# A change to a kernel

A Trainium2 kernel in Tile for eight cores. Each change is traced through the code before it is run; then its result is given, and at the end why.

## The inputs

From the reference program:

~~~python
D_MODEL = 1024
BATCH = 1
SEQ = 512
DEPTH = 2
HEAD_DIM = 64
NA_HEADS = 8
DIFF_HEADS = 4
GQA_Q_HEADS = 8
GQA_KV_HEADS = 2
BRANCH_WIDTH = 512
N_BRANCHES = 3
D_FF = 2816
GRID_W = 64
NA_WIN_ROWS = 8
NA_WIN_COLS = 16
WINDOW = 128
BLOCK = 128
T5_BUCKETS = 32
T5_MAX_DIST = 128
T5_HEADS = DIFF_HEADS + GQA_Q_HEADS
NEG_INF = -1e30
EPS = 1e-6
PROJ_SPLITS = (
    NA_HEADS * HEAD_DIM, NA_HEADS * HEAD_DIM, NA_HEADS * HEAD_DIM,
    DIFF_HEADS * 2 * HEAD_DIM, DIFF_HEADS * 2 * HEAD_DIM, DIFF_HEADS * 2 * HEAD_DIM,
    GQA_Q_HEADS * HEAD_DIM, GQA_KV_HEADS * HEAD_DIM, GQA_KV_HEADS * HEAD_DIM,
)
W_IN_COLS = sum(PROJ_SPLITS)
PROJ_OFFSETS = tuple(sum(PROJ_SPLITS[:i + 1]) for i in range(len(PROJ_SPLITS) - 1))
kernel_name = "hybrid_parallel_gated_encoder"
_drawn_inputs = setup_float32
def setup_float32(seed: int = 0) -> dict:
    key = jax.random.key(0)
    ks = jax.random.split(key, 16)
    def nrm(k, shape, scale):
        return jax.random.normal(k, shape, jnp.float32) * scale
    return {
        "x": nrm(ks[0], (BATCH, SEQ, D_MODEL), 1.0),
        "w_in": nrm(ks[1], (DEPTH, D_MODEL, W_IN_COLS), D_MODEL ** -0.5),
        "w_branch": nrm(ks[2], (DEPTH, N_BRANCHES, BRANCH_WIDTH, D_MODEL), BRANCH_WIDTH ** -0.5),
        "w_gate": nrm(ks[3], (DEPTH, D_MODEL, N_BRANCHES * D_MODEL), D_MODEL ** -0.5),
        "b_gate": nrm(ks[4], (DEPTH, N_BRANCHES * D_MODEL), 0.02),
        "w_o": nrm(ks[5], (DEPTH, D_MODEL, D_MODEL), D_MODEL ** -0.5),
        "norm_g": 1.0 + nrm(ks[6], (DEPTH, 3, D_MODEL), 0.02),
        "final_g": 1.0 + nrm(ks[7], (D_MODEL,), 0.02),
        "ffn_w_gate": nrm(ks[8], (DEPTH, 2, D_MODEL, D_FF), D_MODEL ** -0.5),
        "ffn_w_up": nrm(ks[9], (DEPTH, 2, D_MODEL, D_FF), D_MODEL ** -0.5),
        "ffn_w_down": nrm(ks[10], (DEPTH, 2, D_FF, D_MODEL), D_FF ** -0.5),
        "na_rpb": nrm(ks[11], (DEPTH, NA_HEADS, 2 * NA_WIN_ROWS - 1, 2 * NA_WIN_COLS - 1), 0.1),
        "diff_lambda": nrm(ks[12], (DEPTH, 4, HEAD_DIM), 0.1),
        "diff_subln_g": 1.0 + nrm(ks[13], (DEPTH, 2 * HEAD_DIM), 0.02),
        "gqa_sink": nrm(ks[14], (DEPTH, GQA_Q_HEADS), 0.5),
        "rel_bias_table": nrm(ks[15], (T5_BUCKETS, T5_HEADS), 0.1),
    }
def setup_float32(seed=0):
    import zlib
    import numpy as np
    out = dict(_drawn_inputs(seed))
    spreads = {}
    factors = {'b_gate': 8.0,
     'final_g': 2.855,
     'na_rpb': 6.242,
     'diff_lambda': 2.699,
     'diff_subln_g': 4.578,
     'gqa_sink': 8.0}
    for name, (base, spread) in spreads.items():
        noise = np.random.default_rng([zlib.crc32(name.encode()), seed]).standard_normal(out[name].shape)
        drawn = base * np.exp(spread * noise) if base else spread * noise
        out[name] = __import__('jax').numpy.asarray(drawn.astype(out[name].dtype))
    for name, factor in factors.items():
        out[name] = (out[name] * factor).astype(out[name].dtype)
    return out
def setup_inputs():
    return {k: jnp.asarray(v).astype(jnp.bfloat16) for k, v in setup_float32(0).items()}
~~~

## The kernel

This version passes the check below. Parts that the changes do not touch are left out, as marked.

~~~python
import math
import ml_dtypes
import numpy as np
from concourse import bass, mybir
BF = mybir.dt.bfloat16
F32 = mybir.dt.float32
ALU = mybir.AluOpType
ACT = mybir.ActivationFunctionType
GROUPS = [list(range(8))]
# ... lines 10 to 17 stand in the diff
    return {
        "final_g": (a,),
        "ffn_w_gate": (None, None, None, a),
        "ffn_w_up": (None, None, None, a),
        "ffn_w_down": (None, None, a, None),
        "w_branch": (None, None, None, a),
# ... lines 24 to 47 left out
def kernel(tc, ins, outs):
    nc = tc.nc
    v, sc, gp, te, sy = nc.vector, nc.scalar, nc.gpsimd, nc.tensor, nc.sync
# ... lines 51 to 59 left out
    with (
        tc.sbuf_pool(name="wts", bufs=1) as wp,
        tc.sbuf_pool(name="keep", bufs=1) as kp,
        tc.sbuf_pool(name="work", bufs=2) as sp,
        tc.psum_pool(name="ps", bufs=8) as pp,
        tc.manual_schedule(engines={ET.PE, ET.DVE, ET.Activation, ET.SP}),
    ):
        def psum(dtype=F32, n=512):
            return pp.tile([128, n], dtype, tag="ps", name="ps")
        def bc_cols(ap, n):
# ... lines 70 to 78 stand in the diff
        grow = kp.tile([8, 128], BF, name="grow")
        sc.dma_start(out=grow[:], in_=ins["norm_g"][0, 0].rearrange("(k p) -> k p", p=128))
        onehot = kp.tile([33, 1024], BF, name="onehot")
        sc.dma_start(out=onehot[:], in_=d_onehot[:, :])
        namask = kp.tile([128, 64], BF, name="namask")
        sc.dma_start(out=namask[:], in_=d_namask[:, :])
        queue = []
        def wdma(out, in_):
            i = sy.dma_start(out=out, in_=in_)
            if len(queue) >= FREE:
                tc.add_manual_dep(
                    i.ins,
                    queue[-DEPTH].ins.name,
                    mybir.DependencyInfo(mybir.DependencyClass.Sync, mybir.DependencyReason.DATA),
# ... lines 93 to 120 stand in the diff
        par = kp.tile([128, 2], F32, name="par")
        sy.dma_start(out=par[:], in_=d_par[bass.ds(pid, 1), :].broadcast_to([128, 2]))
        tabs = kp.tile([33, 2], BF, name="tabs")
        v.memset(tabs[32:33, 0:1], 0.0)
        v.memset(tabs[32:33, 1:2], 1.0)
        sy.dma_start(out=tabs[0:32, 0:1], in_=ins["rel_bias_table"][:, bass.ds(pid // 2, 1)])
        sy.dma_start(out=tabs[0:32, 1:2], in_=ins["rel_bias_table"][:, bass.ds(pid + 4, 1)])
        lamw = kp.tile([128, 2, 4, 64], BF, name="lamw")
        sy.dma_start(
            out=lamw[:],
            in_=ins["diff_lambda"][:, :, :].rearrange("l a d -> (l a d)").unsqueeze(0)
            .broadcast_to([128, 512]).rearrange("p (l a d) -> p l a d", l=2, a=4),
        )
        subg = kp.tile([128, 2], BF, name="subg")
        sy.dma_start(out=subg[:], in_=ins["diff_subln_g"][:, :].rearrange("l p -> p l"))
        bgr = kp.tile([128, 2, 3], BF, name="bgr")
        for l in range(2):
            sy.dma_start(
                out=bgr[:, l, :],
                in_=ins["b_gate"][l].rearrange("(b f) -> f b", b=3)[bass.ds(pid * 128, 128), :],
            )
        sinkr = kp.tile([128, 2], BF, name="sinkr")
        sy.dma_start(out=sinkr[:], in_=ins["gqa_sink"][:, :].rearrange("l o -> o l").broadcast_to([128, 2]))
        win, wgt, wac, wbb, wo = {}, {}, {}, {}, {}
        def load_attn(l, part):
            if part == 0:
                win[l] = wp.tile([128, 8, 768], BF, tag="win", name=f"win{l}")
            w, src = win[l], ins["w_in"][l]
            def col(c0, off, n):
                for k in range(0, 8, 512 // n):
                    wdma(
                        w[:, k : k + 512 // n, c0 : c0 + n],
                        src[k * 128 : (k + 512 // n) * 128, bass.ds(off, n)].rearrange("(k p) m -> p k m", p=128),
                    )
            h, kvh = pid // 2, pid // 4
            if part == 0:
                col(256, h * 128 + 1536, 128)
                col(384, h * 128 + 2048, 128)
                col(0, pid * 64, 64)
                col(64, pid * 64 + 3072, 64)
            else:
                col(128, pid * 64 + 512, 64)
                col(192, kvh * 64 + 3584, 64)
                col(512, pid * 64 + 1024, 64)
                col(576, h * 128 + 2560, 128)
                col(704, kvh * 64 + 3712, 64)
        def load_gate(l):
            g = wp.tile([128, 8, 3, 128], BF, tag="wgt", name=f"wgt{l}")
            for b in range(3):
                for k in range(0, 8, 4):
                    wdma(
                        g[:, k : k + 4, b, :],
                        ins["w_gate"][l][k * 128 : k * 128 + 512, bass.ds(pid * 128 + b * 1024, 128)].rearrange(
# ... lines 174 to 177 left out
        def load_out(l):
            a = wp.tile([128, 8, 128], BF, name=f"wac{l}")
            wdma(a[0:64], ins["w_branch"][l, 0].rearrange("(r p) m -> p r m", p=64))
            wdma(a[64:128], ins["w_branch"][l, 2].rearrange("(r p) m -> p r m", p=64))
            b_ = wp.tile([128, 4, 128], BF, name=f"wbb{l}")
            wdma(b_[:], ins["w_branch"][l, 1].rearrange("(r p) m -> p r m", p=128))
            o = wp.tile([128, 8, 128], BF, name=f"wo{l}")
            for k in range(0, 8, 4):
                wdma(
                    o[:, k : k + 4, :],
                    ins["w_o"][l][k * 128 : k * 128 + 512, :].rearrange("(r p) m -> p r m", p=128),
                )
# ... lines 190 to 199 stand in the diff
        xgo = {}
# ... lines 201 to 206 stand in the diff
            v.tensor_scalar(hg32[:], g32[:], 0.5, None, ALU.mult)
            pt = psum(BF, 1024)
            for b in range(4):
                te.transpose(pt[:, b * 128 : (b + 1) * 128], xin[:, b, :], ident[:])
            for s in range(2):
                sc.copy(xres[s][:], pt[:, s * HT : (s + 1) * HT])
                next_xg(s, 1)
        def next_xg(s, gi):
            t = sp.tile([128, HT], F32, tag=f"xgo{s}", bufs=1, name="xgo")
            v.tensor_scalar(t[:], xres[s][:], g32[:, gi : gi + 1], None, ALU.mult)
            xgo[s] = t
        gk = kp.tile([128, 8], F32, name="gk")
        def first_g():
            ps = psum(BF, 1024)
            te.transpose(ps[:, 0:8], grow[:], ident[0:8, 0:8])
            v.tensor_copy(gk[:], ps[:, 0:8])
        def first(s):
            o = Half()
            def turn_x():
                o.bank = [psum(BF, 1024) for _ in range(2)]
                for k in range(8):
                    for b in range(2):
                        c0 = (k % 4) * HT + b * 128
                        te.transpose(
                            o.bank[k // 4][:, c0 : c0 + 128], xa[s][:, b, k * 128 : (k + 1) * 128], ident[:]
                        )
            def scale_x():
# ... lines 234 to 240 stand in the diff
            def norm_x():
                ss = sp.tile([128, 2], F32, tag=f"rct{s}", bufs=1, name="ss")
                for b in range(2):
                    junk = sp.tile([128, 1024], BF, tag=f"yac{s}", bufs=1, name="junk")
                    sc.activation(junk[:], xa[s][:, b, :], ACT.Square, scale=1.0 / 32, accum_out=ss[:, b : b + 1])
                t = sp.tile([128, 2], F32, tag=f"rcu{s}", bufs=1, name="rcu")
                gp.tensor_scalar(t[:], ss[:], EPS, None, ALU.add)
                o.rc = sp.tile([128, 2], F32, tag=f"rc{s}", name="rc")
                gp.tensor_tensor(o.rc[:], t[:], mhalf[:, 0:2], ALU.pow)
            o.pre, o.red, o.upd, o.ssq = lambda: None, turn_x, scale_x, norm_x
            return o
        def bcasts(stream, items):
            with tc.collective(
                replica_groups=GROUPS, shared_outs=[d for d, *_ in items], sems=len(items), stream=stream
            ) as cc:
                incs = []
                for sem, (d, s_, mode, pat) in zip(cc.sems, items):
                    incs.append(cc.remote_dma_broadcast_einops(d, s_, remote_sem=sem, **{mode: pat}))
                for sem, inc, (d, *_) in zip(cc.sems, incs, items):
                    cc.wait_inc(sem, inc, acquire=[d])
# ... lines 261 to 273 stand in the diff
            o.sq = sp.tile([128, HT], BF, tag=f"sq{s}", bufs=1, name="sq")
            sc.activation(o.sq[:], xres[s][:], ACT.Square)
            if gi < 6:
                next_xg(s, gi + 1)
        def send_q(s, o):
            ps = psum()
            te.matmul(ps[0:1, 0:HT], lhsT=ones[:, 0:1], rhs=o.sq[:], start=True, stop=True)
            row = sp.tile([1, HT], BF, tag=f"row{s}", bufs=1, name="row")
            sc.copy(row[:], ps[0:1, 0:HT])
            o.sg = sp.tile([8, HT], BF, tag=f"sg{s}", bufs=1, name="sg")
            bcasts(f"q{s}", [(o.sg[:], row[:], "repeat", "R p f -> S (R p) f")])
        def rcol(s, o):
            if hasattr(o, "rc"):
                return o.rc
            sg = o.sg
            ps = psum()
            for b in range(2):
                te.matmul(
                    ps[:, b : b + 1], lhsT=sg[:, b * 128 : (b + 1) * 128], rhs=inv[0:8, 0:1], start=True, stop=True
                )
            t = sp.tile([128, 2], F32, tag=f"rct{s}", bufs=1, name="rct")
            v.tensor_scalar(t[:], ps[:, 0:2], EPS, None, ALU.add)
            r = sp.tile([128, 2], F32, tag=f"rc{s}", name="rc")
            gp.tensor_tensor(r[:], t[:], mhalf[:, 0:2], ALU.pow)
            return r
        def rdiag(s, rc):
            dg = sp.tile([128, HT], BF, tag=f"rdg{s}", bufs=1, name="rdg")
            for b in range(2):
                v.tensor_scalar(dg[:, b * 128 : (b + 1) * 128], ident[:], rc[:, b : b + 1], None, ALU.mult)
            return dg
        def rbc(s, dg):
            ps = psum()
            te.matmul(ps[:, 0:HT], lhsT=ones[:], rhs=dg[:], start=True, stop=True)
# ... lines 307 to 378 stand in the diff
                        for j in js:
                            te.matmul(
# ... lines 381 to 390 stand in the diff
                if q == 3:
                    v.tensor_copy(dst[:, 0:HT], db[q][:, 0:HT])
                    sc.copy(dst[:, HT:512], db[q][:, HT:512])
                elif q == 1:
                    v.tensor_copy(dst, db[q][:])
                else:
                    sc.copy(dst, db[q][:])
# ... lines 398 to 403 stand in the diff
                if got is None:
                    return
                o.t4 = sp.tile([128, 4, HT], BF, tag=f"yac{s}", bufs=1, name="t4")
                v.tensor_tensor(o.t4[:], got[:, 0:4, :], got[:, 4:8, :], ALU.add)
            def red():
                if got is None:
                    o.ps = mm()
                    return
                o.ps = psum()
                for r_ in range(4):
                    te.matmul(o.ps[:, 0:HT], lhsT=ident[:], rhs=o.t4[:, r_, :], start=r_ == 0, stop=r_ == 3)
            def upd():
                add_term(s, gi, o, o.ps[:, 0:HT])
            def ssq():
                send_q(s, o)
            o.pre, o.red, o.upd, o.ssq = pre, red, upd, ssq
            return o
        nab, bdt, bgt, neglam, subs, hb, nsink, ebs, nraw = {}, None, None, {}, {}, {}, {}, {}, {}
        t5w = None
        def t5_vectors():
            for which, scr in ((0, scr_d), (1, scr_g)):
                vec = sp.tile([128, 1024], BF, tag=f"md{which}", bufs=1, name="vec")
                tb = tabs[:, which : which + 1].broadcast_to([33, 128])
                for hf in range(2):
                    ps = psum()
                    te.matmul(ps[:], lhsT=tb, rhs=onehot[:, hf * 512 : (hf + 1) * 512], start=True, stop=True)
                    sc.activation(vec[:, hf * 512 : (hf + 1) * 512], ps[:], ACT.Copy, scale=8.0)
                sy.dma_start(out=scr[0 : 128 * 1024].rearrange("(p j) -> p j", j=1024), in_=vec[:])
        def t5_load():
            nonlocal t5w, bgt
            t5w = sp.tile([128, 896], BF, tag="vt", bufs=1, name="bdw")
            sy.dma_start(
                out=t5w[:], in_=scr_d[127 : 127 + 128 * 1023].rearrange("(p j) -> p j", j=1023)[:, 0:896]
            )
            bgt = kp.tile([128, 384], BF, name="bgt")
            sy.dma_start(
                out=bgt[:], in_=scr_g[383 : 383 + 128 * 1023].rearrange("(p j) -> p j", j=1023)[:, 0:384]
            )
        def t5_end():
            nonlocal bdt
            bdt = kp.tile([128, 768], BF, name="bdt")
            v.tensor_scalar(bdt[:], t5w[:, 128:896], par[:, 0:1], None, ALU.mult)
            v.scalar_tensor_tensor(bdt[:], t5w[:, 0:768], par[:, 1:2], bdt[:], ALU.mult, ALU.add)
        def na_store(l):
            sy.dma_start(
                out=scr_n[l][:].rearrange("(r j) -> r j", j=465),
                in_=ins["na_rpb"][l, 0].rearrange("a b -> (a b)").unsqueeze(0).broadcast_to([REP, 465]),
            )
        def na_load(l):
            raw = sp.tile([128, 528], BF, tag=f"yb{l}", bufs=1, name="nraw")
            for up in range(2):
                base = 480 - 31 * up
                sy.dma_start(
                    out=raw[64 * up : 64 * up + 64, 0:498],
# ... lines 458 to 460 left out
        def na_end(l):
            nb = kp.tile([128, 15, 64], BF, name=f"nb{l}")
            for c0 in (0, 31, 62):
                n = min(31, 64 - c0)
                win_ = nraw[l][:, c0 : c0 + 465].rearrange("p (a b) -> p a b", b=31)[:, :, 0:n]
                v.scalar_tensor_tensor(
                    nb[:, :, c0 : c0 + n], win_, 8.0, bc_cols(namask[:, c0 : c0 + n], 15), ALU.mult, ALU.add
                )
            nab[l] = nb
            pr = kp.tile([128, 2, 64], F32, tag="lampr", name="lampr")
            v.tensor_tensor(pr[:], lamw[:, l, 0:4:2, :], lamw[:, l, 1:4:2, :], ALU.mult)
            sm = kp.tile([128, 2], F32, tag="lamsm", name="lamsm")
            v.tensor_reduce(sm[:], pr[:], mybir.AxisListType.X, ALU.add)
            ex = kp.tile([128, 2], F32, tag="lamex", name="lamex")
            sc.activation(ex[:], sm[:], ACT.Exp)
            nl = kp.tile([128, 1], F32, name=f"neglam{l}")
            lam_init = 0.8 - 0.6 * math.exp(-0.3 * l)
            v.scalar_tensor_tensor(nl[:], ex[:, 1:2], -lam_init, ex[:, 0:1], ALU.add, ALU.subtract)
            neglam[l] = nl
            sg_ = kp.tile([128, 1], F32, name=f"subs{l}")
            v.tensor_scalar(sg_[:], subg[:, l : l + 1], 1.0 - lam_init, None, ALU.mult)
            subs[l] = sg_
            h_ = kp.tile([128, 3], F32, name=f"hb{l}")
            v.tensor_scalar(h_[:], bgr[:, l, :], 0.5, None, ALU.mult)
            hb[l] = h_
            ns = kp.tile([128, 1], F32, name=f"nsink{l}")
            v.tensor_scalar(ns[:], sinkr[:, l : l + 1], -1.0, None, ALU.mult)
            nsink[l] = ns
        sx_g = [kp.tile([128, 400], F32, name=f"sxg{t}") for t in range(4)]
        def score_tile(name):
            return sp.tile([128, 512], F32, tag="sx", bufs=4, name=name)
        def ttr(ps, bias, init, out_s):
# ... lines 493 to 511 left out
        def turn(p, dg, nb_, tag, eng=None):
            pt = psum()
# ... lines 514 to 521 left out
            pb = sp.tile([128, 512], BF, tag="pt" + tag, bufs=3, name="pt")
            (eng or sc.copy)(pb[:, 0 : nb_ * 128], pt[:, 0 : nb_ * 128])
            return pb
        def attention(l, inp, pend, next_gi):
# ... lines 526 to 531 left out
            def proj_bank(s, c0):
                bank = psum()
# ... lines 534 to 584 left out
            def gate(s, b):
                ps = psum()
# ... lines 587 to 591 left out
            def gate_out(s, b):
                gr = sp.tile([128, HT], F32, tag="gr", bufs=3, name="gr")
# ... lines 594 to 615 left out
            def turn_diff(e0, g0, e1_, g1):
                pt = psum()
# ... lines 618 to 629 left out
            def pv_diff(ab):
                po = psum()
                for kt in range(4):
                    te.matmul(
# ... lines 634 to 639 left out
                sq = sp.tile([128, 128], BF, tag="dsq", name="dsq")
                ss = sp.tile([128, 1], F32, tag="dss", name="dss")
                sc.activation(sq[:], po[:, 0:128], ACT.Square, scale=128.0**-0.5, accum_out=ss[:])
                t1 = sp.tile([128, 1], F32, tag="dt1", name="dt1")
                gp.tensor_scalar(t1[:], ss[:], EPS, None, ALU.add)
                rd = sp.tile([128, 1], F32, tag="drd", name="drd")
                gp.tensor_tensor(rd[:], t1[:], mhalf[:, 0:1], ALU.pow)
# ... lines 647 to 651 left out
            def sub_dd(po):
                dd = sp.tile([128, 128], BF, tag="ddg", name="ddg")
                v.tensor_scalar(dd[:], ident[:], po[1][:], None, ALU.mult)
                return dd
            def sub_send(s, ob, dd):
                pq = psum()
                te.matmul(pq[:, 0:128], lhsT=ob[:], rhs=dd[:], start=True, stop=True)
                dmsg = sp.tile([128, 128], BF, tag=f"dmsg{s}", bufs=1, name="dmsg")
                sc.activation(dmsg[:], pq[:, 0:128], ACT.Copy, scale=subs[l][:])
                yb = sp.tile([128, 8, 128], BF, tag=f"yb{s}", bufs=1, name="yb")
                bcasts(f"d{s}", [(yb[:], dmsg[:], "repeat", "R p f -> S p R f")])
                return yb
            def pv(py, half, b, pb, k0, nb_):
                r0, c0 = (0, 0) if half == 0 else (64, 192)
                for kt in range(nb_):
                    te.matmul(
                        py[r0 : r0 + 64, b * 128 : (b + 1) * 128],
                        lhsT=vt[:, k0 + kt, c0 : c0 + 64],
# ... lines 670 to 673 left out
            def y_send(s, py):
                ymsg = sp.tile([128, HT], BF, tag=f"ymsg{s}", bufs=1, name="ymsg")
                sc.copy(ymsg[:], py[:, 0:HT])
                yac = sp.tile([128, 8, HT], BF, tag=f"yac{s}", bufs=1, name="yac")
                bcasts(f"y{s}", [(yac[:], ymsg[:], "repeat", "R p f -> S p R f")])
                return yac
            def branches(s, yac, yb):
                pa, pc, pb_ = psum(), psum(), psum()
                for r_ in range(8):
                    te.matmul(
                        pa[:, 0:HT], lhsT=wac[l][0:64, r_, :], rhs=yac[0:64, r_, :], start=r_ == 0, stop=r_ == 7
                    )
                    te.matmul(
                        pc[:, 0:HT], lhsT=wac[l][64:128, r_, :], rhs=yac[64:128, r_, :], start=r_ == 0, stop=r_ == 7
                    )
                for h in range(4):
                    te.matmul(
# ... lines 691 to 697 left out
                for b, ps in ((0, pa), (2, pc), (1, pb_)):
                    m_ = sp.tile([128, HT], F32, tag=f"m{b}", name="m")
                    v.scalar_tensor_tensor(m_[:], tg[s, b][:], 1.0, ps[:, 0:HT], ALU.add, ALU.mult)
                    ms.append(m_)
                    if b == 2:
                        v.tensor_tensor(ms[0][:], ms[0][:], ms[1][:], ALU.add)
                mm = sp.tile([128, HT], BF, tag=f"mm{s}", bufs=1, name="mm")
                v.tensor_tensor(mm[:], ms[0][:], ms[2][:], ALU.add)
                md = sp.tile([128, 8, HT], BF, tag=f"md{s}", bufs=1, name="md")
                bcasts(f"m{s}", [(md[:], mm[:], "repeat", "R p f -> S p R f")])
                return md
            def out_mm(md):
                ps = psum()
                for r_ in range(8):
                    te.matmul(ps[:, 0:HT], lhsT=wo[l][:, r_, :], rhs=md[:, r_, :], start=r_ == 0, stop=r_ == 7)
                return ps
            proj(0, pend)
            if pend:
                pend.red()
            keep_kd(0)
            if pend:
                pend.upd()
            values(0)
            keep_qd(0)
            keep_kac(0)
            keep_qa(0)
# ... lines 724 to 733 stand in the diff
            e1, e2, e3, e4 = psum(), psum(), psum(), psum()
            s_diff(e1[:, 0:256], 0, 0, 0, 256)
            s_diff(e2[:, 0:256], 0, 1, 0, 256)
            s_na(e1[:, 256:512], 0, 0, 256)
            s_gqa(e2[:, 256:512], 0, 0, 256)
            s_na(e3[:, 0:256], 1, 0, 256)
            s_gqa(e4[:, 0:256], 1, 0, 256)
            xd = [score_tile("sxd") for _ in range(2)]
            xn = [score_tile("sxn") for _ in range(2)]
            nd0 = ttr(e1[:, 0:256], b_diff(0, 0, 256), BIG, xd[0][:, 0:256])
            nd1 = ttr(e2[:, 0:256], b_diff(0, 0, 256), BIG, xd[1][:, 0:256])
            nn0 = ttr(e1[:, 256:512], b_na(0, 0, 256), BIG, xn[0][:, 0:256])
            ng0 = ttr(e2[:, 256:512], b_gqa(0, 0, 256), nsink[l][:], sx_g[0][:, 0:256])
            nn1 = ttr(e3[:, 0:256], b_na(1, 0, 256), BIG, xn[1][:, 0:256])
            ng1 = ttr(e4[:, 0:256], b_gqa(1, 0, 256), nsink[l][:], sx_g[1][:, 0:256])
            eg0 = expo(sx_g[0], 257, ng0, "g")
            gate(0, 1)
# ... lines 751 to 756 stand in the diff
            values(1, (0,))
            l1, l2, l3 = psum(), psum(), psum()
            s_diff(l1[:, 0:256], 0, 0, 256, 512)
            s_diff(l2[:, 0:256], 0, 1, 256, 512)
            s_na(l1[:, 256:512], 0, 256, 512)
            s_gqa(l2[:, 256:384], 1, 256, 384)
# ... lines 763 to 772 left out
            ps_d = [psum(), psum()]
# ... lines 774 to 785 left out
            xd = [score_tile("sxd") for _ in range(2)]
            nd0 = ttr(ps_d[0][:], b_diff(1, 0, 512), BIG, xd[0][:])
            ps_n, ps_g = [None, None], [None, None]
            ps_n[0] = psum()
# ... lines 790 to 801 left out
            py = psum()
# ... lines 803 to 808 left out
            xn = [score_tile("sxn") for _ in range(2)]
            nn0 = ttr(ps_n[0][:], b_na(2, 0, 512), BIG, xn[0][:])
            en0 = expo(xn[0], 512, nn0, "n")
            ps_n[1], ps_g[0], ps_g[1] = psum(), psum(), psum()
# ... lines 813 to 839 left out
            py = psum()
# ... lines 841 to 849 left out
            gate_out(1, 2)
            warm_table(ACT.Silu)
            t0 = tail(0, next_gi, lambda: out_mm(md0))
            t0.red()
            t0.upd()
            md1 = branches(1, yac1, yb1)
# ... lines 856 to 888 stand in the diff
        for l in range(2):
            if l == 0:
                load_ffn(1, 0)
                load_out(1)
            cur = attention(l, cur, cur[1], 3 * l + 2)
            if l == 0:
# ... lines 895 to 917 stand in the diff
~~~

## The check

Each version is built for the chip and then run in the instruction-level simulator with its race detector on. The run must end, and the outputs must be finite and agree with the reference within bounds. A version can fail by a data race, a semaphore race, a deadlock, NaN or inf, wrong values, a read of memory that it has not written, or a refusal by the build. The simulator fills memory that was never written with NaN and refuses most reads of bytes that still belong to an earlier tile. Tile gives a tile its slot at its first write; tiles of one tag take their slots in the order in which the code first writes them, while other ready work may be reordered; a deadlock over slots is found when the kernel is built.

## Change 1, to the kernel above

~~~diff
--- before.py
+++ after.py
@@ -10,8 +10,8 @@
 EPS = 1e-6
 HT = 256
 NEG = -1e30
-DEPTH = 4
-FREE = 30
+DEPTH = 3
+FREE = 20
 ET = mybir.EngineType
 def input_shard_spec():
     a = ("core_a", "core_b", "hbm")
@@ -70,9 +70,9 @@
             return ap.unsqueeze(1).broadcast_to([ap.shape[0], n, ap.shape[1]])
         xa = [sp.tile([128, 2, 1024], BF, tag=f"got{s}", bufs=1, name="xa") for s in range(2)]
         def load_x(s):
-            sy.dma_start(
-                out=xa[s][:], in_=ins["x"][0, s * HT : (s + 1) * HT, :].rearrange("(b p) f -> p b f", p=128)
-            )
+            for b in range(2):
+                t0 = s * HT + b * 128
+                sy.dma_start(out=xa[s][:, b, :], in_=ins["x"][0, t0 : t0 + 128, :])
         load_x(0)
         ident = kp.tile([128, 128], BF, name="ident")
         sc.dma_start(out=ident[:], in_=d_ident[:, :])
@@ -93,28 +93,29 @@
                     reason="bounded prefetch",
                 )
             queue.append(i)
-        wg, wu, wd = {}, {}, {}
+        wgu, wd = {}, {}
         def load_ffn(l, i):
-            g = wp.tile([128, 8, 352], BF, tag="wg", bufs=2, name=f"wg{l}{i}")
-            u = wp.tile([128, 8, 352], BF, tag="wu", bufs=2, name=f"wu{l}{i}")
+            w = wp.tile([128, 8, 704], BF, tag="wgu", bufs=2, name=f"wgu{l}{i}")
             d = wp.tile([128, 3, 1024], BF, tag="wd", bufs=2, name=f"wd{l}{i}")
             gs = ins["ffn_w_gate"][l, i].rearrange("(k p) m -> p k m", p=128)
             us = ins["ffn_w_up"][l, i].rearrange("(k p) m -> p k m", p=128)
-            for w, ws in ((g, gs), (u, us)):
+            for c0, ws in ((0, gs), (352, us)):
                 for q in range(0, 8, 2):
-                    wdma(w[:, q : q + 2, :], ws[:, q : q + 2, :])
+                    wdma(w[:, q : q + 2, c0 : c0 + 352], ws[:, q : q + 2, :])
             if l == 0 and i == 0:
                 load_x(1)
             for k in range(2):
                 wdma(d[:, k, :], ins["ffn_w_down"][l, i, k * 128 : k * 128 + 128, :])
             wdma(d[0:96, 2, :], ins["ffn_w_down"][l, i, 256:352, :])
-            wg[l, i], wu[l, i], wd[l, i] = g, u, d
+            wgu[l, i], wd[l, i] = w, d
         load_ffn(0, 0)
         pid = sy.partition_id()
         xin = kp.tile([128, 4, 128], BF, name="xin")
         sy.dma_start(
             out=xin[:], in_=ins["x"][0][:, bass.ds(pid * 128, 128)].rearrange("(b p) f -> p b f", p=128)
         )
+        gfr = kp.tile([128, 128], BF, name="gfr")
+        sy.dma_start(out=gfr[:], in_=ins["final_g"][:].unsqueeze(0).broadcast_to([128, 128]))
         graw = kp.tile([7, 128], BF, name="graw")
         sy.dma_start(out=graw[0:6, :], in_=ins["norm_g"][:, :, bass.ds(pid * 128, 128)].rearrange("l i p -> (l i) p"))
         sy.dma_start(out=graw[6:7, :], in_=ins["final_g"][:].unsqueeze(0))
@@ -190,10 +191,20 @@
             wac[l], wbb[l], wo[l] = a, b_, o
         ones = kp.tile([128, 128], BF, name="ones")
         v.memset(ones[:], 1.0)
+        wake = sp.tile([128, 512], BF, tag="ptn", bufs=3, name="wake")
+        v.memset(wake[:], 0.0)
+        ps = psum()
+        for _ in range(8):
+            te.matmul(ps[:], lhsT=ones[:], rhs=wake[:], start=True, stop=True)
         inv = kp.tile([8, 1], BF, name="inv")
         v.memset(inv[:], 1.0 / 1024)
         mhalf = kp.tile([128, 2], F32, name="mhalf")
         v.memset(mhalf[:], -0.5)
+        scrap = kp.tile([128, 1], F32, name="scrap")
+        def warm_table(func):
+            sc.activation(scrap[:], mhalf[:, 0:1], func)
+        warm_table(ACT.Silu)
+        identf = kp.tile([128, 128], F32, name="identf")
         xres = [kp.tile([128, HT], F32, name=f"xres{s}") for s in range(2)]
         g32 = kp.tile([128, 7], F32, name="g32")
         hg32 = kp.tile([128, 7], F32, name="hg32")
@@ -201,6 +212,7 @@
         class Half:
             pass
         def own_x():
+            v.tensor_copy(identf[:], ident[:])
             ps = psum(BF, 1024)
             te.transpose(ps[:, 0:7], graw[:], ident[0:7, 0:7])
             v.tensor_copy(g32[:], ps[:, 0:7])
@@ -234,7 +246,7 @@
                 o.xg = sp.tile([128, 8, HT], BF, tag=f"xg{s}", bufs=1, name="xg")
                 for k in range(8):
                     src = o.bank[k // 4][:, (k % 4) * HT : (k % 4 + 1) * HT]
-                    if k % 2 == 0:
+                    if k in (0, 1, 2, 4, 6):
                         v.tensor_scalar(o.xg[:, k, :], src, gk[:, k : k + 1], None, ALU.mult)
                     else:
                         sc.activation(o.xg[:, k, :], src, ACT.Copy, scale=gk[:, k : k + 1])
@@ -261,13 +273,6 @@
         def add_term(s, gi, o, src):
             msg = sp.tile([128, HT], BF, tag=f"msg{s}", bufs=1, name="msg")
             v.scalar_tensor_tensor(msg[:], src, hg32[:, gi : gi + 1], xgo[s][:], ALU.mult, ALU.add)
-            if gi == 6:
-                pt = psum(BF, 1024)
-                for b in range(2):
-                    te.transpose(pt[:, b * 128 : (b + 1) * 128], msg[:, b * 128 : (b + 1) * 128], ident[:])
-                on = sp.tile([128, HT], BF, tag=f"on{s}", bufs=1, name="on")
-                v.tensor_copy(on[:], pt[:, 0:HT])
-                msg = on
             o.xg = sp.tile([128, 8, HT], BF, tag=f"xg{s}", bufs=1, name="xg")
             bcasts(f"x{s}", [(o.xg[:], msg[:], "repeat", "R p f -> S p R f")])
             v.scalar_tensor_tensor(xres[s][:], src, 0.5, xres[s][:], ALU.mult, ALU.add)
@@ -307,72 +312,98 @@
             r = sp.tile([128, HT], F32, tag=f"r{s}", name="r")
             sc.copy(r[:], ps[:, 0:HT])
             return r
-        scrap = kp.tile([128, 1], F32, name="scrap")
-        def warm_table(func):
-            sc.activation(scrap[:], mhalf[:, 0:1], func)
         MS = (128, 128, 96)
         def reduce_mm(got):
             ps = psum()
             for r_ in range(8):
                 te.matmul(ps[:, 0:HT], lhsT=ident[:], rhs=got[:, r_, :], start=r_ == 0, stop=r_ == 7)
             return ps
-        def ffn_half(s, l, i, inp, pend):
-            g, u, d = wg[l, i], wu[l, i], wd[l, i]
-            banks, gus, sis, acts = [], [], [], []
-            def up(j, es=(0, 1)):
-                m = MS[j]
-                if 0 in es:
-                    banks.append(psum())
-                bank = banks[j]
-                for e in es:
-                    w = (g, u)[e]
-                    for k in range(8):
+        def ffn_half(s, l, i, inp, pend, first_=False, last=False):
+            w, d = wgu[l, i], wd[l, i]
+            banks, gus, sis, acts = {}, {}, {}, {}
+            def up(j, e):
+                if e == 0:
+                    banks[j] = psum()
+                for k in range(8):
+                    te.matmul(
+                        banks[j][:, e * HT : (e + 1) * HT],
+                        lhsT=w[:, k, e * 352 + j * 128 : e * 352 + j * 128 + 128],
+                        rhs=inp.xg[:, k, :],
+                        start=k == 0,
+                        stop=k == 7,
+                    )
+            def up_rest():
+                banks[2] = psum()
+                for k in range(8):
+                    for b in range(2):
                         te.matmul(
-                            bank[0:m, e * HT : (e + 1) * HT],
-                            lhsT=w[:, k, j * 128 : j * 128 + m],
-                            rhs=inp.xg[:, k, :],
-                            start=k == 0,
+                            banks[2][:, b * 192 : (b + 1) * 192].rearrange("p (e m) -> p e m", e=2),
+                            lhsT=inp.xg[:, k, b * 128 : (b + 1) * 128],
+                            rhs=w[:, k, :].rearrange("p (e m) -> p e m", e=2)[:, :, 256:352],
+                            start=k == 0 and b == 0,
                             stop=k == 7,
+                            skip_group_check=True,
                         )
+            def act_rest(rc):
+                si = sp.tile([128, 2, 96], BF, tag=f"sr{s}", bufs=1, name="sr")
+                t = sp.tile([128, 2, 96], BF, tag=f"tr{s}", bufs=1, name="tr")
+                for b in range(2):
+                    c0 = b * 192
+                    sc.activation(si[:, b, :], banks[2][:, c0 : c0 + 96], ACT.Silu, scale=rc[:, b : b + 1])
+                    v.scalar_tensor_tensor(
+                        t[:, b, :], banks[2][:, c0 + 96 : c0 + 192], rc[:, b : b + 1], si[:, b, :], ALU.mult, ALU.mult
+                    )
+                return t
+            def turn_rest(t):
+                pt = psum(BF, 1024)
+                for b in range(2):
+                    te.transpose(pt[0:96, b * 128 : (b + 1) * 128], t[:, b, :], ident[:])
+                a = sp.tile([128, HT], BF, tag=f"act{s}2", bufs=1, name="act")
+                sc.copy(a[0:96], pt[0:96, 0:HT])
+                acts[2] = a
             def gu(j):
-                m = MS[j]
-                t = sp.tile([128, 2, HT], BF, tag=f"gu{s}", bufs=3, name="gu")
-                v.tensor_tensor(
-                    t[0:m], banks[j][0:m, :].rearrange("p (e t) -> p e t", e=2), bc_cols(r[0:m, :], 2), ALU.mult
-                )
-                si = sp.tile([128, HT], BF, tag=f"si{s}", bufs=3, name="si")
-                sc.activation(si[0:m], t[0:m, 0, :], ACT.Silu)
-                gus.append(t)
-                sis.append(si)
+                t = sp.tile([128, 2, HT], BF, tag=f"gu{s}", bufs=2, name="gu")
+                v.tensor_tensor(t[:], banks[j][:].rearrange("p (e t) -> p e t", e=2), bc_cols(r[:], 2), ALU.mult)
+                si = sp.tile([128, HT], BF, tag=f"si{s}", bufs=2, name="si")
+                sc.activation(si[:], t[:, 0, :], ACT.Silu)
+                gus[j], sis[j] = t, si
             def fin(j):
-                m = MS[j]
                 a = sp.tile([128, HT], BF, tag=f"act{s}{j}", bufs=1, name="act")
-                v.tensor_tensor(a[0:m], sis[j][0:m], gus[j][0:m, 1, :], ALU.mult)
-                acts.append(a)
-            up(0, (0,))
-            rc = rcol(s, inp)
-            up(0, (1,))
-            up(1, (0,))
+                v.tensor_tensor(a[:], sis[j][:], gus[j][:, 1, :], ALU.mult)
+                acts[j] = a
+            if first_:
+                up(0, 0)
+                up(0, 1)
+                up_rest()
+                rc = rcol(s, inp)
+            else:
+                up_rest()
+                rc = rcol(s, inp)
+                up(0, 0)
+                up(0, 1)
             dg = rdiag(s, rc)
+            tr = act_rest(rc)
             if pend:
                 pend.pre()
             r = rbc(s, dg)
-            up(1, (1,))
+            up(1, 0)
+            gu(0)
             if pend:
                 pend.red()
-            gu(0)
+            turn_rest(tr)
+            up(1, 1)
             if pend:
                 pend.upd()
-            up(2)
+            fin(0)
             gu(1)
-            fin(0)
-            fin(1)
-            if pend:
-                pend.ssq()
-            gu(2)
-            fin(2)
+            if last:
+                fin(1)
+                if pend:
+                    pend.ssq()
+                return last_down(d, acts)
             db = [psum() for _ in range(4)]
-            for js in ((0, 1), (2,)):
+            first_mm = True
+            for js in ((2, 0), (1,)):
                 for q in range(4):
                     for e in range(2):
                         c0 = (2 * q + e) * 128
@@ -381,10 +412,15 @@
                                 db[q][:, e * HT : (e + 1) * HT],
                                 lhsT=d[0 : MS[j], j, c0 : c0 + 128],
                                 rhs=acts[j][0 : MS[j], :],
-                                start=j == 0 and e == 0,
-                                stop=j == 2,
+                                start=j == 2 and e == 0,
+                                stop=j == 1,
                                 skip_group_check=True,
                             )
+                    if first_mm and q == 1:
+                        first_mm = False
+                        fin(1)
+                        if pend:
+                            pend.ssq()
             part = sp.tile([128, 8, HT], BF, tag=f"part{s}", bufs=1, name="part")
             for q in range(4):
                 dst = part[:, 2 * q : 2 * q + 2, :].rearrange("p e t -> p (e t)")
@@ -398,6 +434,83 @@
             got = sp.tile([128, 8, HT], BF, tag=f"got{s}", bufs=1, name="got")
             bcasts(f"a{s}", [(got[:], part[:], "rearrange", "R p S f -> S p R f")])
             return got
+        def last_down(d, acts):
+            gots = []
+            for b in range(2):
+                db = [psum(), psum()]
+                for j in (2, 0, 1):
+                    for m in range(8):
+                        te.matmul(
+                            db[m // 4][:, (m % 4) * 128 : (m % 4 + 1) * 128],
+                            lhsT=d[0 : MS[j], j, m * 128 : m * 128 + 128],
+                            rhs=acts[j][0 : MS[j], b * 128 : (b + 1) * 128],
+                            start=j == 2 and m % 4 == 0,
+                            stop=j == 1,
+                            skip_group_check=True,
+                        )
+                part = sp.tile([128, 8, 128], BF, tag=f"part{b}", bufs=1, name="partb")
+                sc.copy(part[:, 0:4, :].rearrange("p e t -> p (e t)"), db[0][:])
+                v.tensor_copy(part[:, 4:8, :].rearrange("p e t -> p (e t)"), db[1][:])
+                got = sp.tile([128, 8, 128], BF, tag=f"md{b}", bufs=1, name="gotb")
+                bcasts(f"a{b}", [(got[:], part[:], "rearrange", "R p S f -> S p R f")])
+                gots.append(got)
+            return gots
+        def own_turned():
+            t = sp.tile([128, 4, 128], F32, tag="sx", bufs=4, name="xt")
+            ps = psum()
+            for b in range(4):
+                te.transpose(
+                    ps[:, b * 128 : (b + 1) * 128], xres[b // 2][:, (b % 2) * 128 : (b % 2 + 1) * 128], identf[:]
+                )
+            v.tensor_copy(t[:].rearrange("p b f -> p (b f)"), ps[:])
+            return t
+        def final_tail(xt, blocks, got, ch):
+            o, n = Half(), len(blocks)
+            def red():
+                o.ps = psum()
+                for b in range(n):
+                    for r_ in range(8):
+                        te.matmul(
+                            o.ps[:, b * 128 : (b + 1) * 128],
+                            lhsT=got[:, r_, b * 128 : (b + 1) * 128],
+                            rhs=ident[:],
+                            start=r_ == 0,
+                            stop=r_ == 7,
+                        )
+            def upd():
+                y = sp.tile([128, n, 128], F32, tag="gr", bufs=3, name="y")
+                for b, t in enumerate(blocks):
+                    v.scalar_tensor_tensor(
+                        y[:, b, :], o.ps[:, b * 128 : (b + 1) * 128], 0.5, xt[:, t, :], ALU.mult, ALU.add
+                    )
+                msg = sp.tile([128, n, 128], BF, tag=f"msg{ch}", bufs=1, name="ymsg")
+                v.tensor_tensor(msg[:], y[:], bc_cols(gfr[:], n), ALU.mult)
+                o.out = sp.tile([128, 8, n, 128], BF, tag=f"xg{ch}", bufs=1, name="out")
+                bcasts(f"x{ch}", [(o.out[:].rearrange("p r b f -> p r (b f)"),
+                                   msg[:].rearrange("p b f -> p (b f)"), "repeat", "R p f -> S p R f")])
+                o.ss = sp.tile([128, n], F32, tag=f"rct{ch}", bufs=1, name="ss")
+                for b in range(n):
+                    junk = sp.tile([128, 128], BF, tag="dsq", name="junk")
+                    sc.activation(junk[:], y[:, b, :], ACT.Square, scale=1.0 / 32, accum_out=o.ss[:, b : b + 1])
+            def ssq():
+                o.sg = sp.tile([128, 8, n], F32, tag=f"sgf{ch}", bufs=1, name="sgf")
+                bcasts(f"q{ch}", [(o.sg[:], o.ss[:], "repeat", "R p f -> S p R f")])
+            def store():
+                t = sp.tile([128, n], F32, tag=f"rcu{ch}", bufs=1, name="rf")
+                v.tensor_reduce(t[:], o.sg[:].rearrange("p r b -> p b r"), mybir.AxisListType.X, ALU.add)
+                t2 = sp.tile([128, n], F32, tag=f"rcv{ch}", bufs=1, name="rf2")
+                gp.tensor_scalar(t2[:], t[:], EPS, None, ALU.add)
+                rc = sp.tile([128, n], F32, tag=f"rc{ch}", name="rf3")
+                gp.tensor_tensor(rc[:], t2[:], mhalf[:, 0:n], ALU.pow)
+                for b, tb in enumerate(blocks):
+                    res = sp.tile([128, 8, 128], BF, tag=f"yac{tb % 2}", bufs=1, name="res")
+                    v.tensor_scalar(res[:, 0:4, :], o.out[:, 0:4, b, :], rc[:, b : b + 1], None, ALU.mult)
+                    sc.activation(res[:, 4:8, :], o.out[:, 4:8, b, :], ACT.Copy, scale=rc[:, b : b + 1])
+                    sy.dma_start(
+                        out=outs[0][0, tb * 128 : tb * 128 + 128, :], in_=res[:].rearrange("p r f -> p (r f)")
+                    )
+            o.pre, o.red, o.upd, o.ssq, o.store = lambda: None, red, upd, ssq, store
+            return o
         def tail(s, gi, mm, got=None):
             o = Half()
             def pre():
@@ -724,10 +837,6 @@
             if pend:
                 pend.ssq()
             gate(0, 0)
-            if l == 0:
-                t5_end()
-                na_end(0)
-                na_end(1)
             for t in range(4):
                 n = GK[t][1] - GK[t][0]
                 v.tensor_copy(sx_g[t][:, n : n + 1], nsink[l][:])
@@ -751,6 +860,8 @@
             gate_out(0, 0)
             gate_out(0, 1)
             gg0 = diag(eg0[1])
+            if l == 0:
+                na_end(1)
             proj(1)
             keep_kd(1)
             keep_kac(1)
@@ -856,33 +967,32 @@
             t0.ssq()
             t1 = tail(1, next_gi, lambda: out_mm(md1))
             return [t0, t1]
-        def ffn(l, i, cur, pend, gi, between=None, pe=False):
-            got = ffn_half(0, l, i, cur[0], pend)
+        def ffn(l, i, cur, pend, gi, between=None):
+            got = ffn_half(0, l, i, cur[0], pend, first_=l == 0 and i == 0)
             ta = tail(0, gi, None, got)
             if between:
                 between()
             got_b = ffn_half(1, l, i, cur[1], ta)
-            if pe:
-                return [ta, tail(1, gi, lambda: reduce_mm(got_b))]
             return [ta, tail(1, gi, None, got_b)]
         def second():
             own_x()
             t5_vectors()
+            na_end(0)
         first_g()
         cur = [first(0), first(1)]
         cur[0].red()
+        cur[0].ssq()
         cur[0].upd()
-        cur[0].ssq()
-        warm_table(ACT.Silu)
         for l in range(2):
             na_store(l)
         load_attn(0, 0)
-        load_attn(0, 1)
         for l in range(2):
             na_load(l)
-        cur = ffn(0, 0, cur, cur[1], 1, second, pe=False)
+        load_attn(0, 1)
+        cur = ffn(0, 0, cur, cur[1], 1, second)
         warm_table(ACT.Exp)
         t5_load()
+        t5_end()
         load_gate(0)
         load_out(0)
         load_ffn(0, 1)
@@ -895,23 +1005,22 @@
                 load_attn(1, 0)
                 load_attn(1, 1)
                 load_gate(1)
-            cur = ffn(l, 1, cur, cur[1], 3 * l + 3, pe=l == 1)
             if l == 0:
+                cur = ffn(l, 1, cur, cur[1], 3)
                 load_ffn(1, 1)
-                cur = ffn(1, 0, cur, cur[1], 4, pe=False)
+                cur = ffn(1, 0, cur, cur[1], 4)
                 warm_table(ACT.Exp)
-        cur[1].pre()
-        cur[1].red()
-        cur[1].upd()
-        cur[1].ssq()
-        for s in range(2):
-            rc = rcol(s, cur[s])
-            for b in range(2):
-                res = sp.tile([128, 8, 128], BF, tag=("yac", "md")[s] + str(b), bufs=1, name="res")
-                src = cur[s].xg[:, :, b * 128 : (b + 1) * 128]
-                if b == 0:
-                    v.tensor_scalar(res[:], src, rc[:, b : b + 1], None, ALU.mult)
-                else:
-                    sc.activation(res[:], src, ACT.Copy, scale=rc[:, b : b + 1])
-                t0 = s * HT + b * 128
-                sy.dma_start(out=outs[0][0, t0 : t0 + 128, :], in_=res[:].rearrange("p r f -> p (r f)"))
+        got = ffn_half(0, 1, 1, cur[0], cur[1])
+        xt = own_turned()
+        fa = final_tail(xt, (0, 1), got, 0)
+        gots = ffn_half(1, 1, 1, cur[1], fa, last=True)
+        fb = [final_tail(xt, (2 + b,), gots[b], 1 - b) for b in range(2)]
+        fb[0].red()
+        fb[0].upd()
+        fb[0].ssq()
+        fa.store()
+        fb[1].red()
+        fb[1].upd()
+        fb[1].ssq()
+        fb[0].store()
+        fb[1].store()
~~~

### Trace

1. Diff in order.
- DEPTH/FREE 4/30 → 3/20: prefetch dependency.
- load_x: two DMAs per half.
- load_ffn: wg and wu merge into wgu [128,8,704].
- gfr: new [128,128] broadcast load.
- wake (tag ptn), eight dummy matmuls into one bank; scrap and the Silu warm-up move up; identf F32.
- scale_x: k=1 moves from ACT to DVE.
- add_term: gi==6 branch removed.
- ffn_half: third chunk computed token-major in banks[2] (tags sr, tr); gu and si bufs 3→2; down order 2, 0, 1; fin(1) and ssq inside the down loop.
- New last_down, own_turned, final_tail (tags part, md, sx, gr, msg, xg, rct, sgf, rcu, rcv, rc, yac).
- t5_end, na_end(0) and na_end(1) move; pe argument goes; new ending.

2. Prefetch. `queue[-DEPTH]` with length ≥ 20 names the wdma three back, issued earlier on the same SP queue. The dependency points backward, so it adds no cycle. The FFN weight slots keep two buffers.

3. Merged weights. Gate occupies columns 0..351 and up 352..703. up(1,1) reads 352+128=480..607, which is up column 128..255. up_rest views (e m) with m=352 and takes 256:352, giving gate 256..351 and up 256..351. All are written by the q loop, four DMAs each.

4. Early constants. wake is memset before the matmuls read it, as is ones. The bank is never read; its slot frees after the matmuls. `warm_table` reads mhalf, memset two lines above. identf is written in own_x from ident, long before own_turned. The ptn shape [128,512] BF equals turn's.

5. up_rest accumulation. Order: k=0,b=0 with start; k=0,b=1 without; ... k=7,b=1. Could b=1 add onto stale data? The first matmul clears bits over the whole bank on all four quadrants; as the Trainium skill's PSUM page says, a matmul without first_mm overwrites where the bit is clear. Columns 0..191 and 192..383 are disjoint. The k=0,b=1 matmul therefore overwrites and later ones add. Output, [128,2,96], matches rhs [128,2,96], N=192.

6. act_rest and turn_rest. rc is [128 tokens,2], and banks[2] partitions are tokens, so a per-partition scale by rc[:,b] is the right normaliser. Gate is columns c0..c0+95, up c0+96..c0+191, matching e order. scalar_tensor_tensor has one PSUM tensor input. Transposes take [128,96] to pt[0:96, 128 columns] in BF with even unit-step runs. acts[2] rows 0:96 are written and read with MS[2]=96; rows 96..127 are never read.

7. rc availability. In the first call, cur[0].ssq() creates rc before ffn. cur[1].ssq runs in half 0, and half 1 then finds `o.rc`. Tails have no rc but have sg from send_q, issued by ssq in the other half before the consumer. That order holds in every pairing.

8. gu/fin. Only j=0 and 1 use gu now, so two buffers suffice. up(1,0) and up(1,1) straddle red and turn_rest, but those write other banks; e=1's start clears bits after e=0's group has ended at k=7.

9. PSUM slots, normal half: rest, rcol, b0, rbc, b1, red, pt, db0, db1, send_q, db2, db3: twelve first writes, eight slots. db1 is ninth, so db1, send_q, db2 and db3 need four earlier banks back. Read earlier are rest (by act_rest on ACT and DVE), rcol's bank, b0 (gu(0)) and rbc (copied into r). All these reads precede, in code, anything that waits for db. With the first pend, red takes two banks and send_q is absent; the same count. Does send_q inside the down loop stall PE on something behind it? It needs sq, produced by ACT in upd, whose input is red's bank, already issued. No cycle.

10. Down accumulation. First pass js=(2,0): at j=2,e=0 start; j=2,e=1 finds cleared bits and overwrites; j=0 adds. Within (q,e) j runs 2 then 0, so e=0's j=0 precedes e=1's j=2, in other columns. Second pass j=1 adds with acts[1], written by fin(1) at q==1 of the first pass. Good.

11. last_down. Per b, j outer 2,0,1 and m inner 0..7; start at m=0 and m=4, first into each bank. fin(1) precedes the early return. part is [128,8,128] with m as destination core; gots land in md0, md1. Tags part and md carry larger earlier tiles, so slots fit.

12. own_turned. Are both xres halves final? ffn_half(0,1,1,cur[0],cur[1]) runs cur[1].upd, adding the gi=5 term to xres[1]; t0.upd did xres[0]. F32 transposes with identf into an F32 bank, 4×128=512 columns, exactly one bank. xt [128,4,128] F32 is 2048 bytes, equal to sx.

13. final_tail arithmetic. lhsT=got[:, r, tokens], rhs=ident gives token-major sums over eight cores. y = 0.5·sum + xt; msg = y·final_g slice; ss = Σ(y/32)² over 128 features, summed over eight cores in store by a reduce over r: mean over 1024. rc = (·+EPS)^-0.5 multiplies per token. res is [token, r, f], feature r·128+f. This matches the old result with final_g applied before the scale. F32 reduce output avoids low-precision accumulation. GpSimd touches only SBUF here.

14. Reuse in the ending. fa.out is xg0; its former holder was read by half 0's up matmuls. fb[0] uses ch 1, so xg1, read by half 1's ups. fb[1] uses ch 0: xg0, sgf0 and rct0 are fa's; `fa.store()` stands before `fb[1].red()`, so fa's reads are issued before the new first writes. Could a peer overwrite fa.out before this core's store? The collective lists the destination in shared_outs, as every bcast on stream x0 does, so the slot's earlier accesses gate it. res: blocks 0,1 use yac0,yac1; blocks 2,3 reuse them after the output DMA. The small F32 broadcasts of 8 or 4 bytes per row use the same einops pattern as y_send; the Trainium skill calls rows under 512 B slow read-modify-write, and whether adjacent cores' rows could disturb each other is not said there.

15. Moved preparation. na_end(0) runs in second, after na_load(0) was issued; lamw, subg, bgr, sinkr and namask were loaded before. t5_end follows t5_load and precedes attention, so t5w in tag vt is released before values(0). na_end(1) precedes proj(1); nraw[1] holds yb1, which sub_send(1,…) would take; that call is in omitted lines. nab[1], nsink[1] are used only with l=1.

16. Space. Added: gfr 256, identf 512, sr and tr 4×384, sgf and rcv under 200 bytes. Removed: gu 2×1024, si 2×512, on 2×512. The total shrinks.

17. Weighing. No certain fault appears. The riskiest new access is fb[1]'s remote write into xg0 after fa's out, closed by `fa.store()` before `fb[1].upd()` together with shared_outs. Residual risk sits in the tiny F32 broadcasts and the omitted attention lines. The version should pass.

Verdict before the run: it passes the check (chance of passing: 77 in 100).

### Result

The version passed the check.

## Why change 1 passed

A near version deadlocked:

~~~text
concourse.bass_interp.DeadlockException: Deadlock detected!
Tile yb_1251 (needed by I-1253, InstRemoteDMABroadcastHostgenTriggerAnt from kernel.py::265) is waiting for a slot of tag 'yb1' of pool 'work' (bufs=1); all of that tag's slots are held by nraw_240.
Tile wgu11_1714 (needed by I-1716, InstDMACopy from kernel.py::87) is waiting for a slot of tag 'wgu' of pool 'wts' (bufs=2); all of that tag's slots are held by wgu01_630, wgu10_643.
If the tiles on a line above must be live at the same time, raise bufs= for their tag or give some of them another tag.
[cut]
~~~

From that version to this one:

~~~diff
--- before.py
+++ after.py
@@ -861,4 +861,6 @@
             gate_out(0, 1)
             gg0 = diag(eg0[1])
+            if l == 0:
+                na_end(1)
             proj(1)
             keep_kd(1)
@@ -1006,5 +1008,4 @@
             if l == 0:
                 cur = ffn(l, 1, cur, cur[1], 3)
-                na_end(1)
                 load_ffn(1, 1)
                 cur = ffn(1, 0, cur, cur[1], 4)
~~~

The easiest place to break was the moved `na_end(1)`. `na_load(1)` puts its tile in tag `yb1` (`tag=f"yb{l}"`, bufs=1). `sub_send` takes the same tag for s=1, and attention of layer 0 needs that tile, since `md1 = branches(1, yac1, yb1)` reads it. The slot comes free only after `na_end(1)` has read `nraw[1]`.

This version calls `na_end(1)` under `if l == 0:` just before `proj(1)`, ahead of `branches(1, yac1, yb1)`. The `sub_send(1, ...)` call itself is not printed. The kernel before the change had the call earlier still, after `gate(0, 0)`.

The near version put it after `cur = ffn(l, 1, cur, cur[1], 3)`, so the read that frees the slot stood behind work that needs the slot. The message says so: `yb_1251` waits for tag `yb1`, "held by nraw_240". Its second line, `wgu11_1714` waiting on `wgu01_630` and `wgu10_643`, is likely a consequence, because the FFN halves that read those weights come after the blocked attention.

The rule comes from the message and the slot rule under "The check": with bufs=1, the old tile's last read must not depend on the new tile's first write. The build found this cycle, so no program reached a chip.

The trace in hindsight. The forecast was right. Step 15 reached the deciding place, seeing that nraw[1] holds `yb1`, but rested on the unprinted `sub_send` call and did not test the order; step 17 named a different access, xg0, as riskiest. Step 9 is false in "the same count": in the first half `rcol` returns `o.rc` and takes no bank, so the tiles are b0, rest, rbc, b1, two from `turn_x`, pt and four db, 11 against the 12 of a normal half. That does not alter the outcome. The pass settles the doubt of step 14 about tiny F32 broadcasts for the simulator only; on a chip it is not run.

To carry over. When the last read of a tile in a one-buffer tag is moved on an engine whose order `manual_schedule` fixes, check that it still stands before any work of that engine that depends on the next tile of that tag, here `na_end(1)` on DVE against the work that needs the `yb1` broadcast in layer 0's attention.
